# A change to a kernel

A Trainium2 kernel in Tile. Each change is traced through the code before it is run; then its result is given, and at the end why.

## The inputs

From the reference program:

~~~python
D_MODEL = 1024
BATCH = 1
SEQ = 512
DEPTH = 1
DEC_BATCH = 8
DEC_SEQ = 4
PAST_LEN = 4096
PAGE_SIZE = 128
D_CONV = D_MODEL
CONV_K = 31
D_RNN = 5 * D_MODEL // 4
RNN_HEADS = 16
RNN_HEAD_DIM = D_RNN // RNN_HEADS
RNN_CONV_K = 4
RG_C = 8.0
D_FF = 4 * D_MODEL
D_PLE = 256
LN_EPS = 1e-5
DN_ALPHA = (2.0 * DEPTH) ** 0.25
DN_BETA = (8.0 * DEPTH) ** -0.25
OFF_A_VAL = 0
OFF_A_GATE = OFF_A_VAL + D_CONV
OFF_B_X = OFF_A_GATE + D_CONV
OFF_B_GATE = OFF_B_X + D_RNN
OFF_G_A = OFF_B_GATE + D_RNN
OFF_G_B = OFF_G_A + D_MODEL
D_IN = OFF_G_B + D_MODEL
kernel_name = 'conformer_rglru_hybrid_step'
~~~

The reference program's inputs, by name, type and shape:

~~~text
x_prompt: float32 [1, 512, 1024]
x_sample: float32 [8, 4, 1024]
state_conv_a: float32 [1, 8, 30, 1024]
state_conv_b: float32 [1, 8, 3, 1280]
state_h: float32 [1, 8, 1280]
p_prompt: float32 [1, 1, 512, 256]
p_sample: float32 [1, 8, 4, 256]
w_in: float32 [1, 1024, 6656]
w_dw_a: float32 [1, 31, 1024]
b_dw_a: float32 [1, 1024]
ln_a_g: float32 [1, 1024]
ln_a_b: float32 [1, 1024]
w_proj_a: float32 [1, 1024, 1024]
w_dw_b: float32 [1, 4, 1280]
b_dw_b: float32 [1, 1280]
w_rg_a: float32 [1, 16, 80, 80]
b_rg_a: float32 [1, 16, 80]
w_rg_x: float32 [1, 16, 80, 80]
b_rg_x: float32 [1, 16, 80]
rg_lam: float32 [1, 1280]
w_proj_b: float32 [1, 1280, 1024]
w_out: float32 [1, 1024, 1024]
ln1_g: float32 [1, 1024]
ln1_b: float32 [1, 1024]
w_ff1: float32 [1, 1024, 4096]
w_ff2: float32 [1, 4096, 1024]
w_ple_gate: float32 [1, 1024, 1024]
w_ple_proj: float32 [1, 256, 1024]
ln2_g: float32 [1, 1024]
ln2_b: float32 [1, 1024]
~~~

## The kernel

This version passes the check below. Parts that the changes do not touch are left out, as marked.

~~~python
import bisect
from contextlib import ExitStack
import concourse.bass as bass
import concourse.tile as tile
from concourse import mybir
from concourse.masks import make_identity
from concourse._compat import with_exitstack
F32 = mybir.dt.float32
F32R = mybir.dt.float32r
AF = mybir.ActivationFunctionType
OP = mybir.AluOpType
AX = mybir.AxisListType
P = 128
SEQ, NB, NS = 512, 8, 4
T = SEQ + NB * NS
D, DR, DFF, DPLE = 1024, 1280, 4096, 256
HEADS, HD = 16, 80
CK, RK = 31, 4
EPS = 1e-5
ALPHA = 2.0 ** 0.25
PB = 256
HALVES = ((256, 288), (0, 256))
SLOTS = 71
RAW_BUFS = 3
SPLIT_BUFS = 4
LOAD_AHEAD = 4
HI_AHEAD = 3
LO_AHEAD = 2
LEAD = 1.0
CONV_FIRST = 18.0
CONV_STEP = 13.0
RG0_DUE = -0.5
LNA = 64
VARA = 68
HB_AT = (36.0, 48.0)
HB_STEP = (0.8, 0.8)
_PAR_A = ("b_dw_a", "ln_a_g", "ln_a_b", "ln1_g", "ln1_b")
_PAR_R = ("w_dw_b", "b_dw_b", "b_rg_a", "b_rg_x", "rg_lam", "state_h")
class Timed:
    def __init__(self, eng):
        self.eng, self.t = eng, 0.0
    def __getattr__(self, name):
        fn = getattr(self.eng, name)
        def call(out, *args, **kw):
            n = 1
            for d in (args[0] if name == "tensor_reduce" else out).shape[1:]:
                n *= d
            rate = {"reciprocal": 6.4, "tensor_copy": 0.55, "tensor_scalar": 0.6, "memset": 0.3}.get(name, 1.04)
            self.t += (0.02 if name == "memset" else 0.09) + n * rate / 1000.0
            return fn(out, *args, **kw)
        return call
@with_exitstack
def tile_hybrid_step(ctx: ExitStack, tc: tile.TileContext, I, O):
    nc = tc.nc
    ctx.enter_context(tc.manual_schedule())
    cpool = ctx.enter_context(tc.tile_pool(name="const", bufs=1))
    apool = ctx.enter_context(tc.tile_pool(name="act", bufs=SLOTS))
    wpool = ctx.enter_context(tc.tile_pool(name="wts", bufs=1))
    ppool = ctx.enter_context(tc.tile_pool(name="psum", bufs=1, space=bass.MemoryType.PSUM))
    def act(name, dt=F32):
        return apool.tile([P, T], dt, tag="act", name=name)
    def mm_psum(name):
        return ppool.tile([P, 1024], F32, tag="mm", name=name, bufs=3)
    def misc_psum(name):
        return ppool.tile([P, 512], F32, tag="misc", name=name, bufs=2)
    def tok(ps):
        return ps[:, PB:PB + T]
    def tokh(ps, h):
        o, n = HALVES[h]
        return ps[:, PB + o:PB + o + n]
    def cols(t, h):
        o, n = HALVES[h]
        return t[:, o:o + n]
    V, S, G = Timed(nc.vector), nc.scalar, nc.gpsimd
    pe = {"t": 0.0}
    ident = cpool.tile([P, P], F32, name="ident")
    make_identity(nc, ident)
    ones = cpool.tile([P, P], F32R, name="ones")
    eps_t = cpool.tile([P, 1], F32, name="eps_t")
    G.memset(eps_t, EPS)
    ones_f = cpool.tile([P, P], F32, name="ones_f")
    G.memset(ones_f, 1.0 / D)
    S.activation(ones, ones_f, AF.Copy)
    specs = []
    def w_spec(w, row0, nk, col0, ncol):
        src = w[row0:row0 + nk * P, col0:col0 + ncol].rearrange("(k p) m -> p k m", p=P)
        def load(raw):
            nc.sync.dma_start(raw[:, :nk * ncol].rearrange("p (k m) -> p k m", k=nk), src)
        specs.append((load, nk * ncol))
    KT_M0 = (0, 0, 1, 2, 3)
    KT_N = (2, 3, 3, 3, 2)
    KT_BASE = (0, 256, 640, 0, 384)
    def rg_spec(w, g, part):
        kts = (0, 1, 2) if part == 0 else (3, 4)
        used = sum(KT_N[k] for k in kts) * P
        def load(raw):
            G.memset(raw[:, :used], 0.0)
            for hh in range(8):
                lo_r, hi_r = hh * HD, hh * HD + HD
                for kt in kts:
                    a, b = max(lo_r, kt * P), min(hi_r, kt * P + P)
                    if a >= b:
                        continue
                    c0 = KT_BASE[kt] + hh * HD - KT_M0[kt] * P
                    nc.sync.dma_start(raw[a - kt * P:b - kt * P, c0:c0 + HD],
                                      w[g * 8 + hh, a - lo_r:b - lo_r, :])
        specs.append((load, used))
    raws, his, splits = {}, {}, {}
    state = {"next": 0, "loaded": 0, "hi": 0, "lo": 0, "done": 0}
    def load_raw():
        j = state["loaded"]
        raws[j] = wpool.tile([P, 1024], F32, tag="raw", name=f"raw{j}", bufs=RAW_BUFS)
        specs[j][0](raws[j])
        state["loaded"] += 1
    def split_hi():
        j = state["hi"]
        n = specs[j][1]
        his[j] = wpool.tile([P, 1024], F32R, tag="hi", name=f"hi{j}", bufs=SPLIT_BUFS)
        S.activation(his[j][:, :n], raws[j][:, :n], AF.Copy)
        state["hi"] += 1
    def split_lo():
        j = state["lo"]
        n = specs[j][1]
        lo = wpool.tile([P, 1024], F32R, tag="lo", name=f"lo{j}", bufs=SPLIT_BUFS)
        hi, raw = his.pop(j), raws.pop(j)
        V.tensor_sub(lo[:, :n], raw[:, :n], hi[:, :n].bitcast(F32))
        splits[j] = (hi, lo)
        state["lo"] += 1
    def advance(i):
        n = len(specs)
        while state["loaded"] < min(n, i + LOAD_AHEAD + 1):
            load_raw()
        while state["hi"] < min(n, i + HI_AHEAD + 1, state["done"] + SPLIT_BUFS):
            split_hi()
        while state["lo"] < min(state["hi"], i + LO_AHEAD + 1):
            split_lo()
    def next_chunk():
        i = state["next"]
        state["next"] += 1
        need(i)
        for fn in hooks.pop(i, ()):
            fn()
        if i:
            advance(i)
        return splits.pop(i)
    def done(n=1):
        state["done"] += n
        advance(state["next"] - 1)
    beside = []
    hooks = {}
    count = [0]
    def put(order, ready, fn, due=None):
        bisect.insort(beside, (order, count[0], pe["t"] + ready, order if due is None else due, fn))
        count[0] += 1
    def chain(order, ready, *lists, due=None):
        for k in range(max(len(q) for q in lists)):
            for q in lists:
                if k < len(q):
                    put(order, ready, q[k], due)
    def pop(ok):
        for i, it in enumerate(beside):
            if ok(it):
                del beside[i]
                it[4]()
                return True
        return False
    def need(chunk):
        while pop(lambda it: it[3] <= chunk):
            pass
    def fill(lead=None):
        while V.t < pe["t"] + (LEAD if lead is None else lead):
            if not pop(lambda it: it[2] <= pe["t"]):
                V.t = pe["t"]
                return
    def mm(ps, w, c0, a, start, stop, halves=(0, 1)):
        passes = ((w[0], a[0]), (w[0], a[1]), (w[1], a[0]))
        for pi, (ww, aa) in enumerate(passes):
            for h in halves:
                nc.tensor.matmul(tokh(ps, h), ww[:, c0:c0 + P], cols(aa, h),
                                 start=start and pi == 0, stop=stop and pi == 2)
                pe["t"] += HALVES[h][1] / 2400.0
    def plan(w, rows, col0, npair):
        for p in range(npair):
            for r in range(0, rows, 4 * P):
                w_spec(w, r, min(4, (rows - r) // P), col0 + 256 * p, 256)
    def pair(acts, mt0, evac, between=None, nkt=None):
        nkt = nkt or len(acts)
        pss = [mm_psum(f"ps{state['next']}_{j}") for j in range(2)]
        for k0 in range(0, nkt, 4):
            w = next_chunk()
            nk = min(4, nkt - k0)
            for j in range(2):
                for k in range(nk):
                    mm(pss[j], w, k * 256 + j * P, acts[k0 + k], k0 + k == 0, k0 + k == nkt - 1)
                if between is not None and k0 == 0:
                    between(j)
                fill()
                if k0 + nk == nkt:
                    evac(mt0 + j, pss[j], None)
            state["done"] += 1
    def quad_halves(acts, mt0, evac, between=None):
        nkt = len(acts)
        chunks = []
        nch = nkt // 4
        for h in range(2):
            for j in range(4):
                if h == 0 and j % 2 == 0:
                    for _ in range(nch):
                        chunks.append(next_chunk())
                ps = mm_psum(f"psq{state['next']}_{h}_{j}")
                for k in range(nkt):
                    mm(ps, chunks[(j // 2) * nch + k // 4], (k % 4) * 256 + (j % 2) * P, acts[k],
                       k == 0, k == nkt - 1, halves=(h,))
                fill()
                evac(mt0 + j, ps, h)
                if h == 1 and j % 2:
                    done(nch)
                if between is not None:
                    between(h, j)
    def split_act(src, name, hi_eng=None, lo_eng=None):
        hi, lo = act(name + "h", F32R), act(name + "l", F32R)
        S.activation(hi, src, AF.Copy)
        (lo_eng or V).tensor_sub(lo, src, hi.bitcast(F32))
        return hi, lo
    w_in = I["w_in"][0]
    for p in range(4):
        plan(w_in, D, 1024 + 256 * p, 1)
        plan(w_in, D, 256 * p, 1)
    plan(w_in, D, 2048, 3)
    plan(w_in, D, 3328, 3)
    def plan_rg(g):
        for w in ("w_rg_x", "w_rg_a"):
            for part in range(2):
                rg_spec(I[w][0], g, part)
    RG_AT = [len(specs)]
    plan_rg(0)
    plan(w_in, D, 2048 + 768, 2)
    plan(w_in, D, 3328 + 768, 2)
    RG_AT.append(len(specs))
    plan_rg(1)
    plan(w_in, D, 5632, 4)
    PROJ_B = len(specs)
    plan(I["w_proj_b"][0], DR, 0, 4)
    plan(w_in, D, 4608, 4)
    PROJ_A = len(specs)
    plan(I["w_proj_a"][0], D, 0, 4)
    OUT_AT = len(specs)
    plan(I["w_out"][0], D, 0, 4)
    for j in range(2):
        w_spec(I["w_ple_proj"][0], 0, 2, 512 * j, 512)
    plan(I["w_ple_gate"][0], D, 0, 4)
    ff_order = [(1, 0), (1, 1), (2, 0), (1, 2), (2, 1), (1, 3), (2, 2), (2, 3)]
    for kind, q in ff_order:
        if kind == 1:
            plan(I["w_ff1"][0], D, 1024 * q, 4)
        else:
            for p in range(4):
                for r in range(2):
                    w_spec(I["w_ff2"][0], 1024 * q + 512 * r, 4, 256 * p, 256)
    x = []
    x_raw = {}
    def load_x(cts):
        for ct in cts:
            x_raw[ct] = act(f"xr{ct}")
            nc.sync.dma_start(x_raw[ct], I["x"][P * ct:P * ct + P])
    def split_x(cts):
        for ct in cts:
            x.append(split_act(x_raw.pop(ct), f"x{ct}"))
    load_x([0])
    load_raw()
# ... lines 271 to 282 left out
    NA = CK + len(names_a)
    par_a = cpool.tile([P, NA, 8], F32, name="par_a")
    ctx_a = [apool.tile([P, 2, NB, CK - 1 + NS], F32, tag="act", name=f"ctx_a{j}") for j in range(4)]
    R_OFF = {"w_dw_b": 24, "b_dw_b": 28, "b_rg_a": 29, "b_rg_x": 30, "rg_lam": 31, "state_h": 32}
    NR_ = 40
    par_r = cpool.tile([P, NR_, 10], F32, name="par_r")
    ctx_b = cpool.tile([P, 10, NB, RK - 1 + NS], F32, name="ctx_b")
    c2 = cpool.tile([P, 10], F32, name="c2")
    nc4 = cpool.tile([P, 10], F32, name="nc4")
    hl = cpool.tile([P, 10, 1 + NB], F32, name="hl")
    def A(name, ct):
        j = CK + names_a.index(name)
        return par_a[:, j, ct:ct + 1]
    def R(name, ct, k=0):
        j = R_OFF[name] + k
        return par_r[:, j, ct:ct + 1]
    stage = {}
    def load_params():
        for t, n in ((par_a, "par_a"), (par_r, "par_r")):
            nc.sync.dma_start(t, I[n])
    def load_states():
        for j in range(4):
            stage[j] = act(f"sst{j}")
            nc.sync.dma_start(stage[j][:, :2 * NB * (CK - 1)].rearrange("p (c r) -> p c r", c=2),
                              I["state_a"][:, 2 * j:2 * j + 2])
    def place_states():
        G.tensor_copy(ctx_b[:, :, :, 0:RK - 1], par_r[:, 0:24, :].rearrange("p (b r) c -> p c b r", r=RK - 1))
        for j in range(4):
            S.activation(ctx_a[j][:, :, :, 0:CK - 1],
                         stage[j][:, :2 * NB * (CK - 1)].rearrange("p (c b r) -> p c b r", c=2, r=CK - 1), AF.Copy)
    def param_math():
        lam = par_r[:, R_OFF["rg_lam"], :]
        def small(n):
            return cpool.tile([P, 10], F32, name=n)
# ... lines 317 to 319 left out
        S.activation(e, al, AF.Exp, scale=-1.0)
        V.tensor_scalar(d, e, 2.0, None, op0=OP.add)
# ... lines 322 to 329 left out
        V.tensor_scalar(nl, nl, 0.0, None, op0=OP.max)
        V.scalar_tensor_tensor(s, s, 2.0, nl, op0=OP.mult, op1=OP.add)
        V.tensor_scalar(c2, s, 4.0, None, op0=OP.mult)
        V.tensor_scalar(nc4, s, -8.0, None, op0=OP.mult)
    class Norm:
        def __init__(self, name, tiles, total):
            self.n, self.t, self.total = name, tiles, total
            self.mu, self.rs = {}, {}
            self.v = None
            self.s2 = None
            self.sq = {}
        def mean_prep(self, h):
            if self.s2 is None:
                self.s2 = (act(self.n + "sh", F32R), act(self.n + "sl", F32R))
            S.activation(cols(self.s2[0], h), cols(self.total, h), AF.Copy)
            V.tensor_sub(cols(self.s2[1], h), cols(self.total, h), cols(self.s2[0], h).bitcast(F32))
        def _mm(self, pair_, h, nm):
            ps = misc_psum(self.n + nm + str(h))
            o, n = HALVES[h]
            for i in range(2):
                nc.tensor.matmul(ps[:, :n], ones, cols(pair_[i], h), start=i == 0, stop=i == 1)
            return ps[:, :n]
        def mean_mm(self, h):
            self.mu[h] = self._mm(self.s2, h, "mu")
        def center(self, h, ct):
            if self.v is None:
                self.v = act(self.n + "v")
            d = cols(self.t[ct], h)
            V.tensor_sub(d, d, self.mu[h])
            if ct == 0:
                S.activation(cols(self.v, h), d, AF.Square)
            else:
                if (ct, "sq") not in self.sq:
                    self.sq[ct, "sq"] = act(f"{self.n}sq{ct}")
                S.activation(cols(self.sq[ct, "sq"], h), d, AF.Square)
        def add_sq(self, h, ct):
            if ct:
                V.tensor_add(cols(self.v, h), cols(self.v, h), cols(self.sq[ct, "sq"], h))
        def var_prep(self, h):
            S.activation(cols(self.s2[0], h), cols(self.v, h), AF.Copy)
            V.tensor_sub(cols(self.s2[1], h), cols(self.v, h), cols(self.s2[0], h).bitcast(F32))
        def var_mm(self, h):
            ps = self._mm(self.s2, h, "va")
            S.activation(cols(self.v, h), ps, AF.Sqrt, bias=eps_t)
            V.reciprocal(cols(self.v, h), cols(self.v, h))
        def norm(self, h, ct, eng=None):
            d = cols(self.t[ct], h)
            (eng or V).tensor_mul(d, d, cols(self.v, h))
# ... lines 378 to 381 left out
    def evac_gate_a(mt, ps, h):
        sg[mt] = act(f"sg{mt}")
        S.activation(sg[mt], tok(ps), AF.Sigmoid)
# ... lines 385 to 395 left out
    def queue_conv_a(ct):
        def wk(k):
            return par_a[:, k, ct:ct + 1]
        prod = {}
        def products():
            for t in range(NS):
                if t % 2 == 0:
                    prod[t // 2] = apool.tile([P, NB, 2, CK], F32, tag="act", name=f"prod{ct}_{t}")
                G.tensor_mul(prod[t // 2][:, :, t % 2, :], ctx_a[ct // 2][:, ct % 2, :, t:t + CK],
                             par_a[:, 0:CK, ct].unsqueeze(1).to_broadcast([P, NB, CK]))
        def reduce(t):
            cv = conv_s[:, ct, :].rearrange("p (b t) -> p b t", t=NS)
            V.tensor_reduce(cv[:, :, 2 * t:2 * t + 2], prod[t], op=OP.add, axis=AX.X)
        def first():
            ca[ct] = act(f"ca{ct}")
            S.activation(ca[ct][:, :SEQ], u[ct][:, :SEQ], AF.Identity, scale=wk(CK - 1), bias=A("b_dw_a", ct))
            S.activation(ca[ct][:, SEQ:], conv_s[:, ct, :], AF.Identity, bias=A("b_dw_a", ct))
        def tap(k):
            s = CK - 1 - k
            V.scalar_tensor_tensor(ca[ct][:, s:SEQ], u[ct][:, :SEQ - s], wk(k), ca[ct][:, s:SEQ],
                                   op0=OP.mult, op1=OP.add)
        def last():
            if ct == 0:
                sum_a[0] = act("sum_a")
                V.tensor_copy(sum_a[0], ca[ct])
            else:
                G.tensor_add(sum_a[0], sum_a[0], ca[ct])
# ... lines 423 to 425 left out
        conv_steps.append((first, [lambda k=k: tap(k) for k in range(CK - 1)] + [last]))
# ... lines 427 to 430 left out
    conv_s = cpool.tile([P, 8, NB * NS], F32, name="conv_s")
    st_u = cpool.tile([P, 8, CK - 1], F32, name="st_u")
    def store_a():
        nc.sync.dma_start(O[2], st_u)
        for j in range(4):
            nc.sync.dma_start(O[5][:, 2 * j:2 * j + 2], ctx_a[j])
# ... lines 437 to 460 left out
        conv_b_steps.append([lambda k=k: conv_tap_b(mt, k) for k in range(RK - 1)]
                            + [lambda: put(dl + 2, 1.5, lambda: split_cb(mt))])
# ... lines 463 to 465 left out
    def split_cb(ct):
        hi = act(f"cb{ct}h", F32R)
        S.activation(hi, cb[ct], AF.Copy)
        def rest():
            lo = act(f"cb{ct}l", F32R)
            V.tensor_sub(lo, cb[ct], hi.bitcast(F32))
            cbs[ct] = (hi, lo)
        put(RG_AT[ct // 5] - 1, 1.0, rest)
    def conv_tap_b(ct, k):
        s = RK - 1 - k
        V.scalar_tensor_tensor(cb[ct][:, s:SEQ], bx[ct][:, :SEQ - s], par_r[:, R_OFF["w_dw_b"] + k, ct:ct + 1], cb[ct][:, s:SEQ],
                               op0=OP.mult, op1=OP.add)
    def conv_b(ct):
        cb[ct] = act(f"cb{ct}")
        S.activation(cb[ct][:, :SEQ], bx[ct][:, :SEQ], AF.Identity, scale=R("w_dw_b", ct, RK - 1),
                     bias=R("b_dw_b", ct))
    def conv_b_sample(c0):
        ws = R_OFF["w_dw_b"]
        acc_, t = (cpool.tile([P, 2, NB, NS], F32, tag=f"cbs{i}", name=f"cbs{i}_{c0}", bufs=1) for i in range(2))
# ... lines 485 to 492 left out
    tb = cpool.tile([P, 10, RK - 1], F32, name="tb")
    def store_b():
        nc.sync.dma_start(O[3], tb)
        nc.sync.dma_start(O[6], ctx_b)
    for p in range(3):
        pair(x, 2 * p, evac_bx)
    def evac_bgate(mt, ps, h):
        gate[mt] = act(f"gate{mt}")
        S.activation(gate[mt], tok(ps), AF.Gelu_apprx_tanh)
    for p in range(3):
        pair(x, 2 * p, evac_bgate)
    th, sq, aa, gg = ([None] * 10 for _ in range(4))
    def rg_group(g):
        b0 = 5 * g
        def prod(mt, w, isx):
            ps = mm_psum(f"rg{g}_{mt}_{isx}")
            kts = [k for k in range(5) if KT_M0[k] <= mt < KT_M0[k] + KT_N[k]]
            for k in kts:
                c0 = KT_BASE[k] + (mt - KT_M0[k]) * P
                mm(ps, w[0 if k < 3 else 1], c0, cbs[b0 + k], k == kts[0], k == kts[-1])
            ct = b0 + mt
            if not isx:
                th[ct] = act(f"th{ct}")
                S.activation(th[ct], tok(ps), AF.Sigmoid, bias=R("b_rg_a", ct))
            else:
                gg[ct] = act(f"gg{ct}")
                S.activation(gg[ct], tok(ps), AF.Sigmoid, bias=R("b_rg_x", ct))
                G.tensor_mul(gg[ct], gg[ct], cb[ct])
            fill()
        def decay_act(mt):
            ct = b0 + mt
            aa[ct] = act(f"aa{ct}")
            S.activation(aa[ct], th[ct], AF.Exp, scale=nc4[:, ct:ct + 1])
            S.activation(th[ct], th[ct], AF.Tanh, scale=c2[:, ct:ct + 1])
        def roots(mt):
            ct = b0 + mt
            sq[ct] = act(f"sq{ct}")
            S.activation(sq[ct], th[ct], AF.Sqrt)
        def finish(ct, dl, due):
            hi = act(f"hb{ct}h", F32R)
            S.activation(hi, gate[ct], AF.Copy)
            def rest():
                lo = act(f"hb{ct}l", F32R)
                V.tensor_sub(lo, gate[ct], hi.bitcast(F32))
                hb[ct] = (hi, lo)
            put(dl, 1.0, rest, due)
        def scan(mt, dl, due):
            ct = b0 + mt
            t8 = cpool.tile([P, NB], F32, tag="t8", name=f"t8_{ct}", bufs=2)
            a0 = aa[ct][:, SEQ::NS]
            def last():
                V.tensor_tensor_scan(sq[ct], aa[ct], gg[ct], 0.0, op0=OP.mult, op1=OP.add)
                G.tensor_copy(hl[:, ct, :], sq[ct][:, SEQ - 1::NS])
                G.tensor_mul(gate[ct], gate[ct], sq[ct])
                put(dl, 3.0, lambda: finish(ct, dl, due), due)
            return [
                lambda: V.scalar_tensor_tensor(aa[ct], aa[ct], 1.0, th[ct], op0=OP.add, op1=OP.mult),
                lambda: V.scalar_tensor_tensor(sq[ct], aa[ct], -2.0, sq[ct], op0=OP.add, op1=OP.mult),
                lambda: V.memset(sq[ct][:, 0:1], -1.0),
                lambda: V.tensor_scalar(aa[ct], aa[ct], -1.0, 1.0, op0=OP.mult, op1=OP.add),
                lambda: V.scalar_tensor_tensor(gg[ct], gg[ct], -1.0, sq[ct], op0=OP.mult, op1=OP.mult),
                lambda: V.tensor_mul(t8, a0, par_r[:, R_OFF["state_h"]:R_OFF["state_h"] + NB, ct]),
                lambda: V.tensor_add(gg[ct][:, SEQ::NS], gg[ct][:, SEQ::NS], t8),
                lambda: V.memset(a0, 0.0),
                last]
        for isx in (1, 0):
            w = [next_chunk(), next_chunk()]
            for mt in range(5):
                prod(mt, w, isx)
                if mt > 2:
                    done()
        for mt in range(5):
            decay_act(mt)
        for mt in range(5):
            roots(mt)
        for mts in ((0, 1), (2, 3), (4,)):
            dl = HB_AT[g] + mts[0] * HB_STEP[g]
            due = PROJ_B if g else RG_AT[1] + RG0_DUE
            chain(dl, 11.0 + 0.5 * mts[0], *[scan(mt, dl, due) for mt in mts], due=due)
    rg_group(0)
    for p in range(3, 5):
        pair(x, 2 * p, evac_bx)
    put(36, 6.0, store_b)
    for p in range(3, 5):
        pair(x, 2 * p, evac_bgate)
    rg_group(1)
    lna = Norm("lna", ca, None)
# ... lines 580 to 582 left out
        seq = [(h, ct) for ct in range(8) for h in range(2)]
        for i, (h, ct) in enumerate(seq):
# ... lines 585 to 592 left out
        S.activation(y, ca[ct], AF.Identity, scale=A("ln_a_g", ct), bias=A("ln_a_b", ct))
        S.activation(s, y, AF.Sigmoid)
        G.tensor_mul(y, y, s)
        def hi_part():
            hi = act(f"cas{ct}h", F32R)
            S.activation(hi, y, AF.Copy)
            def rest():
                lo = act(f"cas{ct}l", F32R)
                V.tensor_sub(lo, y, hi.bitcast(F32))
                cas[ct] = (hi, lo)
            put(PROJ_A - 0.2 + 0.02 * ct, 1.5, rest, PROJ_A + ct // 4)
        put(PROJ_A - 0.5 + 0.02 * ct, 3.5, hi_part, PROJ_A - 0.5 + ct // 4)
    def lna_mean():
        lna.total = sum_a[0]
        for h in range(2):
            lna.mean_prep(h)
    def lna_mean_mm():
        for h in range(2):
            lna.mean_mm(h)
        lna_center()
    def lna_var():
        for h in range(2):
            lna.var_prep(h)
    def lna_var_mm():
        for h in range(2):
            lna.var_mm(h)
        for ct in range(8):
            put(VARA + 1 + 0.02 * ct, 5.0, lambda ct=ct: lna_out(ct), PROJ_A - 0.8 + ct // 4)
    hooks.update({LNA: [lna_mean], LNA + 1: [lna_mean_mm], VARA: [lna_var], VARA + 1: [lna_var_mm]})
    sb = [None] * 8
    def evac_gb(mt, ps, h):
        sb[mt] = act(f"sb{mt}")
        S.activation(sb[mt], tok(ps), AF.Sigmoid)
    for p in range(4):
        pair(x, 2 * p, evac_gb)
    def evac_projb(mt, ps, h):
        V.tensor_mul(sb[mt], tok(ps), sb[mt])
# ... lines 630 to 634 left out
    def evac_ga(mt, ps, h):
        sa[mt] = act(f"sa{mt}")
        S.activation(sa[mt], tok(ps), AF.Sigmoid)
    for p in range(4):
        pair(x, 2 * p, evac_ga)
    mix = [None] * 8
    def evac_proja(mt, ps, h):
        V.tensor_mul(sa[mt], tok(ps), sa[mt])
        G.tensor_add(sa[mt], sa[mt], sb[mt])
        def hi_part():
            hi = act(f"mix{mt}h", F32R)
            S.activation(hi, sa[mt], AF.Copy)
            def rest():
                lo = act(f"mix{mt}l", F32R)
                V.tensor_sub(lo, sa[mt], hi.bitcast(F32))
                mix[mt] = (hi, lo)
            put(OUT_AT + mt // 4 - 0.5, 0.6, rest)
        put(OUT_AT + mt // 4 - 0.7, 1.5, hi_part)
    for p in range(4):
        pair(cas, 2 * p, evac_proja)
    cas = ca = None
    res = [None] * 8
    sum1 = act("sum1")
    def evac_out(mt, ps, h):
        hs = (0, 1) if h is None else (h,)
        if res[mt] is None:
            res[mt] = act(f"res{mt}")
        for hh in hs if h is not None else (None,):
            r = res[mt] if hh is None else cols(res[mt], hh)
            pp_ = tok(ps) if hh is None else tokh(ps, hh)
            xh = x[mt][0] if hh is None else cols(x[mt][0], hh)
            xl = x[mt][1] if hh is None else cols(x[mt][1], hh)
            st = sum1 if hh is None else cols(sum1, hh)
            V.scalar_tensor_tensor(r, xh.bitcast(F32), ALPHA, pp_, op0=OP.mult, op1=OP.add)
            V.scalar_tensor_tensor(r, xl.bitcast(F32), ALPHA, r, op0=OP.mult, op1=OP.add)
            if mt == 0:
                G.tensor_copy(st, r)
            else:
                V.tensor_add(st, st, r)
    pin = []
    p_raw = [act(f"pr{t}") for t in range(2)]
    for t in range(2):
        nc.sync.dma_start(p_raw[t], I["p"][P * t:P * t + P])
    pair(mix, 0, evac_out, nkt=8)
    pair(mix, 2, evac_out)
    for t in range(2):
        pin.append(split_act(p_raw[t], f"p{t}"))
    ln1 = Norm("ln1", res, sum1)
    x1 = [(act(f"x1h{c}", F32R), act(f"x1l{c}", F32R)) for c in range(8)]
    def center(n, h, cts):
        for ct in cts:
            n.center(h, ct)
            if ct:
                n.add_sq(h, ct - 1)
        if cts[-1] == 7:
            n.add_sq(h, 7)
    def between1(h, j):
        if h == 0 and j == 3:
            ln1.mean_prep(0)
        if h == 1 and j == 0:
            ln1.mean_mm(0)
            center(ln1, 0, range(0, 3))
        if h == 1 and j == 1:
            center(ln1, 0, range(3, 6))
        if h == 1 and j == 2:
            center(ln1, 0, range(6, 8))
            ln1.var_prep(0)
    quad_halves(mix, 4, evac_out, between1)
    ln1.var_mm(0)
    ln1.mean_prep(1)
    def finish1(h):
        def lo(ct):
            V.tensor_sub(cols(x1[ct][1], h), cols(res[ct], h), cols(x1[ct][0], h).bitcast(F32))
        for ct in range(8):
            ln1.norm(h, ct)
            r = cols(res[ct], h)
            S.activation(r, r, AF.Identity, scale=A("ln1_g", ct), bias=A("ln1_b", ct))
            S.activation(cols(x1[ct][0], h), r, AF.Copy)
            if ct > 1:
                lo(ct - 2)
        lo(6)
        lo(7)
    pp = [None] * 8
    for j in range(2):
        w = next_chunk()
        for c in range(4):
            ps = mm_psum(f"pps{j}_{c}")
            for k in range(2):
                mm(ps, w, k * 512 + c * P, pin[k], k == 0, k == 1)
            if j == 0 and c == 0:
                finish1(0)
                ln1.mean_mm(1)
            if j == 0 and c == 2:
                center(ln1, 1, range(8))
                ln1.var_prep(1)
            pp[4 * j + c] = act(f"pp{4 * j + c}")
            S.activation(pp[4 * j + c], tok(ps), AF.Copy)
        done()
    acc = [act(f"acc{c}") for c in range(8)]
    def evac_ple(mt, ps, h):
        sel = (lambda q: q) if h is None else (lambda q: cols(q, h))
        a = sel(acc[mt])
        S.activation(a, tok(ps) if h is None else tokh(ps, h), AF.Sigmoid)
        V.tensor_mul(a, a, sel(pp[mt]))
        for part in x1[mt]:
            V.scalar_tensor_tensor(a, sel(part).bitcast(F32), ALPHA, a, op0=OP.mult, op1=OP.add)
    def between2(h, j):
        if h == 0 and j == 0:
            ln1.var_mm(1)
            finish1(1)
    quad_halves(x1, 0, evac_ple, between2)
    for p in range(2, 4):
        pair(x1, 2 * p, evac_ple)
    res = pp = None
    hid = {}
    def evac_ff1(q):
        hid[q] = [None] * 8
        def f(mt, ps, h):
            t = act(f"ff{q}_{mt}")
            S.activation(t, tok(ps), AF.Relu)
            S.activation(t, t, AF.Square)
            hid[q][mt] = split_act(t, f"hid{q}_{mt}")
        return f
    def evac_ff2(mt, ps, h):
        a = acc[mt] if h is None else cols(acc[mt], h)
        V.tensor_add(a, a, tok(ps) if h is None else tokh(ps, h))
    yp = O[0]
    ys = O[1]
    rows = {}
    stats = {}
    def turn(ps, t, cts, c0):
        nr = P if t < 4 else 32
        for ct in cts:
            nc.tensor.transpose(ps[:nr, c0 + P * (ct % 4):c0 + P * (ct % 4) + P],
                                acc[ct][:, P * t:P * t + nr], ident)
        return ps[:nr, c0:c0 + 512]
    def row_stats(t, j, ps):
        nr = P if t < 4 else 32
        if t not in stats:
            stats[t] = (cpool.tile([P, 2, 6], F32, tag="bn", name=f"bn{t}", bufs=3),
                        cpool.tile([P, 2], F32, tag="mv", name=f"mv{t}", bufs=3))
        V.bn_stats(stats[t][0][:nr, j, :], ps)
    def row_scale(t):
        nr = P if t < 4 else 32
        bn, mv = stats[t]
        V.bn_aggr(mv[:nr], bn[:nr])
        S.activation(mv[:nr, 1:2], mv[:nr, 1:2], AF.Sqrt, bias=eps_t[:nr])
        V.reciprocal(mv[:nr, 1:2], mv[:nr, 1:2])
    def row_out(t, j, ps):
        nr = P if t < 4 else 32
        mv = stats[t][1]
        c = slice(512 * j, 512 * j + 512)
        y = act(f"y{t}_{j}")[:nr, :512]
        V.scalar_tensor_tensor(y, ps, mv[:nr, 0:1], rows["g"][:nr, c], op0=OP.subtract, op1=OP.mult)
        V.scalar_tensor_tensor(y, y, mv[:nr, 1:2], rows["b"][:nr, c], op0=OP.mult, op1=OP.add)
        nc.sync.dma_start((yp[P * t:P * t + P] if t < 4 else ys)[:, c], y)
    def tile_out(t):
        ps = mm_psum(f"yo{t}")
        parts = [turn(ps, t, range(4 * j, 4 * j + 4), 512 * j) for j in range(2)]
        for j in range(2):
            row_stats(t, j, parts[j])
        row_scale(t)
        for j in range(2):
            row_out(t, j, parts[j])
    early = {}
    def between3(h, j):
        if h == 0 and j == 0:
            for nm in ("g", "b"):
                rows[nm] = wpool.tile([P, D], F32, tag="raw", name=f"rows_{nm}", bufs=RAW_BUFS)
                nc.sync.dma_start(rows[nm], I["ln2_" + nm].to_broadcast([P, D]))
        if h == 0 and j == 2:
            for t in (0, 1):
                early[t] = turn(misc_psum(f"ye{t}"), t, range(4), 0)
        if h == 1 and j < 3:
            tile_out((4, 2, 3)[j])
    for kind, q in ff_order:
        if kind == 1:
            e = evac_ff1(q)
            for p in range(4):
                pair(x1, 2 * p, e)
        elif q < 3:
            for p in range(4):
                pair(hid[q], 2 * p, evac_ff2)
            hid[q] = None
        else:
            for p in range(2):
                pair(hid[q], 2 * p, evac_ff2)
            quad_halves(hid[q], 4, evac_ff2, between3)
    for t in (0, 1):
        row_stats(t, 0, early[t])
    ps = mm_psum("yo01")
    late = [turn(ps, t, range(4, 8), 512 * t) for t in (0, 1)]
    for t in (0, 1):
        row_stats(t, 1, late[t])
        row_scale(t)
    for t in (0, 1):
        row_out(t, 0, early[t])
        row_out(t, 1, late[t])
_WEIGHTS = ("w_in", "w_proj_a", "w_rg_a", "w_rg_x", "w_proj_b", "w_out", "w_ff1", "w_ff2", "w_ple_gate",
            "w_ple_proj")
_OUTS = [(SEQ, D), (NB * NS, D), (P, 8, CK - 1), (P, 10, RK - 1), (P, 10, 1 + NB),
         (P, 8, NB, CK - 1 + NS), (P, 10, NB, RK - 1 + NS)]
def layout(inputs):
    import numpy as np
    n = {k: np.asarray(v) for k, v in inputs.items()}
    def per_channel(names, d):
        rows = np.concatenate([n[k].reshape(-1, d) for k in names])
        return rows.reshape(-1, d // P, P).transpose(2, 0, 1)
    out = {k: n[k] for k in _WEIGHTS}
    out["x"] = np.concatenate([n["x_prompt"].reshape(SEQ, D), n["x_sample"].reshape(-1, D)]).T
    out["p"] = np.concatenate([n["p_prompt"].reshape(SEQ, DPLE), n["p_sample"].reshape(-1, DPLE)]).T
    out["par_a"] = per_channel(("w_dw_a",) + _PAR_A, D)
    out["par_r"] = per_channel(("state_conv_b",) + _PAR_R, DR)
    out["state_a"] = n["state_conv_a"].reshape(NB * (CK - 1), 8, P).transpose(2, 1, 0)
    out["ln2_g"], out["ln2_b"] = n["ln2_g"], n["ln2_b"]
    return {k: np.ascontiguousarray(v) for k, v in out.items()}
def unlay(o):
    import numpy as np
    def rows(a, d):
        return np.ascontiguousarray(a.reshape(P, d // P, -1).transpose(2, 1, 0).reshape(-1, d))
    y, ys, ap, bp, h, as_, bs = o
    return (y.reshape(1, SEQ, D), ys.reshape(NB, NS, D), rows(ap, D)[None, None], rows(bp, DR)[None, None],
            rows(h[:, :, 0:1], DR)[None],
            rows(as_[..., NS:], D).reshape(1, NB, CK - 1, D), rows(bs[..., NS:], DR).reshape(1, NB, RK - 1, DR),
            rows(h[:, :, 1:], DR)[None])
def kernel(**inputs):
    import numpy as _np
# ... lines 862 to 865 left out
    for name, a in layout(inputs).items():
        arrays[f"in_{name}_dram"] = a
        ins[name] = nc.dram_tensor(f"in_{name}_dram", a.shape, F32, kind="ExternalInput").ap()
    outs = [nc.dram_tensor(f"out_{i}_dram", s, F32, kind="ExternalOutput").ap() for i, s in enumerate(_OUTS)]
# ... lines 870 to 874 left out
~~~

## The check

Each version is built for the chip and then run in the instruction-level simulator with its race detector on. The run must end, and the outputs must be finite and agree with the reference within bounds. A version can fail by a data race, a semaphore race, a deadlock, NaN or inf, wrong values, a read of memory that it has not written, or a refusal by the build. The simulator fills memory that was never written with NaN and refuses most reads of bytes that still belong to an earlier tile. Tile gives a tile its slot at its first write; tiles of one tag take their slots in the order in which the code first writes them, while other ready work may be reordered; a deadlock over slots is found when the kernel is built.

## Change 1, to the kernel above

~~~diff
--- before.py
+++ after.py
@@ -29,13 +29,18 @@
 LEAD = 1.0
 CONV_FIRST = 18.0
 CONV_STEP = 13.0
-RG0_DUE = -0.5
+RG0_DUE = 2
+DECAY_LATE = ((0, 0), (0, 1))
 LNA = 64
 VARA = 68
 HB_AT = (36.0, 48.0)
 HB_STEP = (0.8, 0.8)
 _PAR_A = ("b_dw_a", "ln_a_g", "ln_a_b", "ln1_g", "ln1_b")
 _PAR_R = ("w_dw_b", "b_dw_b", "b_rg_a", "b_rg_x", "rg_lam", "state_h")
+KT_M0 = (0, 0, 1, 2, 3)
+KT_N = (2, 3, 3, 3, 2)
+KT_BASE = (0, 256, 640, 1024, 1408)
+RG_COLS = (0, 1024, 1664)
 class Timed:
     def __init__(self, eng):
         self.eng, self.t = eng, 0.0
@@ -87,50 +92,47 @@
         def load(raw):
             nc.sync.dma_start(raw[:, :nk * ncol].rearrange("p (k m) -> p k m", k=nk), src)
         specs.append((load, nk * ncol))
-    KT_M0 = (0, 0, 1, 2, 3)
-    KT_N = (2, 3, 3, 3, 2)
-    KT_BASE = (0, 256, 640, 0, 384)
-    def rg_spec(w, g, part):
-        kts = (0, 1, 2) if part == 0 else (3, 4)
-        used = sum(KT_N[k] for k in kts) * P
-        def load(raw):
-            G.memset(raw[:, :used], 0.0)
-            for hh in range(8):
-                lo_r, hi_r = hh * HD, hh * HD + HD
-                for kt in kts:
-                    a, b = max(lo_r, kt * P), min(hi_r, kt * P + P)
-                    if a >= b:
-                        continue
-                    c0 = KT_BASE[kt] + hh * HD - KT_M0[kt] * P
-                    nc.sync.dma_start(raw[a - kt * P:b - kt * P, c0:c0 + HD],
-                                      w[g * 8 + hh, a - lo_r:b - lo_r, :])
-        specs.append((load, used))
-    raws, his, splits = {}, {}, {}
+    def rg_spec(g, gate_, part):
+        src = I["w_rg"][g, gate_, :, RG_COLS[part]:RG_COLS[part + 1]]
+        n = RG_COLS[part + 1] - RG_COLS[part]
+        specs.append((lambda raw: nc.sync.dma_start(raw[:, :n], src), n))
+    raws, his, splits, held = {}, {}, {}, set()
     state = {"next": 0, "loaded": 0, "hi": 0, "lo": 0, "done": 0}
     def load_raw():
         j = state["loaded"]
         raws[j] = wpool.tile([P, 1024], F32, tag="raw", name=f"raw{j}", bufs=RAW_BUFS)
         specs[j][0](raws[j])
         state["loaded"] += 1
+    def parts(j, tag):
+        if j in held:
+            return [act(f"{tag}{j}_{i}", F32R)[:, :512] for i in range(2)]
+        return [wpool.tile([P, 1024], F32R, tag=tag, name=f"{tag}{j}", bufs=SPLIT_BUFS)[:, :specs[j][1]]]
+    def pieces(j, ts):
+        w = specs[j][1] // len(ts)
+        return [(t, raws[j][:, i * w:i * w + w]) for i, t in enumerate(ts)]
     def split_hi():
         j = state["hi"]
-        n = specs[j][1]
-        his[j] = wpool.tile([P, 1024], F32R, tag="hi", name=f"hi{j}", bufs=SPLIT_BUFS)
-        S.activation(his[j][:, :n], raws[j][:, :n], AF.Copy)
+        his[j] = parts(j, "hi")
+        for t, raw in pieces(j, his[j]):
+            S.activation(t, raw, AF.Copy)
         state["hi"] += 1
     def split_lo():
         j = state["lo"]
-        n = specs[j][1]
-        lo = wpool.tile([P, 1024], F32R, tag="lo", name=f"lo{j}", bufs=SPLIT_BUFS)
-        hi, raw = his.pop(j), raws.pop(j)
-        V.tensor_sub(lo[:, :n], raw[:, :n], hi[:, :n].bitcast(F32))
+        lo, hi = parts(j, "lo"), his.pop(j)
+        for (t, raw), th_ in zip(pieces(j, lo), hi):
+            V.tensor_sub(t, raw, th_.bitcast(F32))
+        raws.pop(j)
         splits[j] = (hi, lo)
         state["lo"] += 1
+    def in_buffers(j):
+        return j - sum(1 for k in held if k < j)
+    def may_split(j):
+        return j in held or in_buffers(j) < in_buffers(state["done"]) + SPLIT_BUFS
     def advance(i):
         n = len(specs)
         while state["loaded"] < min(n, i + LOAD_AHEAD + 1):
             load_raw()
-        while state["hi"] < min(n, i + HI_AHEAD + 1, state["done"] + SPLIT_BUFS):
+        while state["hi"] < min(n, i + HI_AHEAD + 1) and may_split(state["hi"]):
             split_hi()
         while state["lo"] < min(state["hi"], i + LO_AHEAD + 1):
             split_lo()
@@ -148,6 +150,7 @@
         advance(state["next"] - 1)
     beside = []
     hooks = {}
+    after = []
     count = [0]
     def put(order, ready, fn, due=None):
         bisect.insort(beside, (order, count[0], pe["t"] + ready, order if due is None else due, fn))
@@ -175,8 +178,9 @@
     def mm(ps, w, c0, a, start, stop, halves=(0, 1)):
         passes = ((w[0], a[0]), (w[0], a[1]), (w[1], a[0]))
         for pi, (ww, aa) in enumerate(passes):
+            c = c0 % 512 if len(ww) > 1 else c0
             for h in halves:
-                nc.tensor.matmul(tokh(ps, h), ww[:, c0:c0 + P], cols(aa, h),
+                nc.tensor.matmul(tokh(ps, h), ww[c0 // 512 if len(ww) > 1 else 0][:, c:c + P], cols(aa, h),
                                  start=start and pi == 0, stop=stop and pi == 2)
                 pe["t"] += HALVES[h][1] / 2400.0
     def plan(w, rows, col0, npair):
@@ -198,12 +202,16 @@
                 if k0 + nk == nkt:
                     evac(mt0 + j, pss[j], None)
             state["done"] += 1
-    def quad_halves(acts, mt0, evac, between=None):
+        fns = after[:]
+        after.clear()
+        for fn in fns:
+            fn()
+    def by_halves(acts, mt0, nmt, evac, between=None):
         nkt = len(acts)
         chunks = []
         nch = nkt // 4
         for h in range(2):
-            for j in range(4):
+            for j in range(nmt):
                 if h == 0 and j % 2 == 0:
                     for _ in range(nch):
                         chunks.append(next_chunk())
@@ -229,9 +237,9 @@
     plan(w_in, D, 2048, 3)
     plan(w_in, D, 3328, 3)
     def plan_rg(g):
-        for w in ("w_rg_x", "w_rg_a"):
+        for gate_ in range(2):
             for part in range(2):
-                rg_spec(I[w][0], g, part)
+                rg_spec(g, gate_, part)
     RG_AT = [len(specs)]
     plan_rg(0)
     plan(w_in, D, 2048 + 768, 2)
@@ -246,8 +254,10 @@
     plan(I["w_proj_a"][0], D, 0, 4)
     OUT_AT = len(specs)
     plan(I["w_out"][0], D, 0, 4)
+    held.update(range(OUT_AT + 4, OUT_AT + 8))
     for j in range(2):
         w_spec(I["w_ple_proj"][0], 0, 2, 512 * j, 512)
+    held.update(range(len(specs) + 4, len(specs) + 8))
     plan(I["w_ple_gate"][0], D, 0, 4)
     ff_order = [(1, 0), (1, 1), (2, 0), (1, 2), (2, 1), (1, 3), (2, 2), (2, 3)]
     for kind, q in ff_order:
@@ -257,6 +267,7 @@
             for p in range(4):
                 for r in range(2):
                     w_spec(I["w_ff2"][0], 1024 * q + 512 * r, 4, 256 * p, 256)
+    held.update(range(len(specs) - 4, len(specs)))
     x = []
     x_raw = {}
     def load_x(cts):
@@ -508,7 +519,7 @@
             ps = mm_psum(f"rg{g}_{mt}_{isx}")
             kts = [k for k in range(5) if KT_M0[k] <= mt < KT_M0[k] + KT_N[k]]
             for k in kts:
-                c0 = KT_BASE[k] + (mt - KT_M0[k]) * P
+                c0 = KT_BASE[k] - RG_COLS[k > 2] + (mt - KT_M0[k]) * P
                 mm(ps, w[0 if k < 3 else 1], c0, cbs[b0 + k], k == kts[0], k == kts[-1])
             ct = b0 + mt
             if not isx:
@@ -561,13 +572,21 @@
                 prod(mt, w, isx)
                 if mt > 2:
                     done()
-        for mt in range(5):
-            decay_act(mt)
-        for mt in range(5):
-            roots(mt)
+        seq = [None] * DECAY_LATE[g][0] + [lambda: [decay_act(mt) for mt in range(5)]] + [None] * DECAY_LATE[g][1] + [
+            lambda: [roots(mt) for mt in range(5)], lambda: scans(g, scan)]
+        def run(q):
+            while q:
+                fn = q.pop(0)
+                if fn is None:
+                    after.append(lambda: run(q))
+                    return
+                fn()
+        run(seq)
+    def scans(g, scan):
         for mts in ((0, 1), (2, 3), (4,)):
+            b0 = 5 * g
             dl = HB_AT[g] + mts[0] * HB_STEP[g]
-            due = PROJ_B if g else RG_AT[1] + RG0_DUE
+            due = PROJ_B + (b0 + mts[0]) // 4 if g else RG_AT[1] + RG0_DUE
             chain(dl, 11.0 + 0.5 * mts[0], *[scan(mt, dl, due) for mt in mts], due=due)
     rg_group(0)
     for p in range(3, 5):
@@ -655,28 +674,22 @@
     cas = ca = None
     res = [None] * 8
     sum1 = act("sum1")
+    x_raw.update({mt: act(f"xres{mt}") for mt in range(8)})
+    for mt in range(8):
+        nc.sync.dma_start(x_raw[mt], I["x"][P * mt:P * mt + P])
     def evac_out(mt, ps, h):
-        hs = (0, 1) if h is None else (h,)
         if res[mt] is None:
             res[mt] = act(f"res{mt}")
-        for hh in hs if h is not None else (None,):
-            r = res[mt] if hh is None else cols(res[mt], hh)
-            pp_ = tok(ps) if hh is None else tokh(ps, hh)
-            xh = x[mt][0] if hh is None else cols(x[mt][0], hh)
-            xl = x[mt][1] if hh is None else cols(x[mt][1], hh)
-            st = sum1 if hh is None else cols(sum1, hh)
-            V.scalar_tensor_tensor(r, xh.bitcast(F32), ALPHA, pp_, op0=OP.mult, op1=OP.add)
-            V.scalar_tensor_tensor(r, xl.bitcast(F32), ALPHA, r, op0=OP.mult, op1=OP.add)
-            if mt == 0:
-                G.tensor_copy(st, r)
-            else:
-                V.tensor_add(st, st, r)
+        r, st = cols(res[mt], h), cols(sum1, h)
+        V.scalar_tensor_tensor(r, cols(x_raw[mt], h), ALPHA, tokh(ps, h), op0=OP.mult, op1=OP.add)
+        if mt == 0:
+            G.tensor_copy(st, r)
+        else:
+            V.tensor_add(st, st, r)
     pin = []
     p_raw = [act(f"pr{t}") for t in range(2)]
     for t in range(2):
         nc.sync.dma_start(p_raw[t], I["p"][P * t:P * t + P])
-    pair(mix, 0, evac_out, nkt=8)
-    pair(mix, 2, evac_out)
     for t in range(2):
         pin.append(split_act(p_raw[t], f"p{t}"))
     ln1 = Norm("ln1", res, sum1)
@@ -688,32 +701,34 @@
                 n.add_sq(h, ct - 1)
         if cts[-1] == 7:
             n.add_sq(h, 7)
-    def between1(h, j):
-        if h == 0 and j == 3:
-            ln1.mean_prep(0)
-        if h == 1 and j == 0:
-            ln1.mean_mm(0)
-            center(ln1, 0, range(0, 3))
-        if h == 1 and j == 1:
-            center(ln1, 0, range(3, 6))
-        if h == 1 and j == 2:
-            center(ln1, 0, range(6, 8))
-            ln1.var_prep(0)
-    quad_halves(mix, 4, evac_out, between1)
-    ln1.var_mm(0)
-    ln1.mean_prep(1)
-    def finish1(h):
+    def finish1(h, cts):
         def lo(ct):
             V.tensor_sub(cols(x1[ct][1], h), cols(res[ct], h), cols(x1[ct][0], h).bitcast(F32))
-        for ct in range(8):
+        for ct in cts:
             ln1.norm(h, ct)
             r = cols(res[ct], h)
             S.activation(r, r, AF.Identity, scale=A("ln1_g", ct), bias=A("ln1_b", ct))
             S.activation(cols(x1[ct][0], h), r, AF.Copy)
-            if ct > 1:
-                lo(ct - 2)
-        lo(6)
-        lo(7)
+            if ct > cts[0]:
+                lo(ct - 1)
+        lo(cts[-1])
+    def between1(h, j):
+        if h == 0 and j == 7:
+            ln1.mean_prep(0)
+        if h == 1:
+            if j == 0:
+                ln1.mean_mm(0)
+            if j < 3:
+                center(ln1, 0, ((0, 1, 2), (3, 4, 5), (6, 7))[j])
+            if j == 2:
+                ln1.var_prep(0)
+            if j == 3:
+                ln1.var_mm(0)
+            if j in (4, 5):
+                finish1(0, range(4 * j - 16, 4 * j - 12))
+            if j == 7:
+                ln1.mean_prep(1)
+    by_halves(mix, 0, 8, evac_out, between1)
     pp = [None] * 8
     for j in range(2):
         w = next_chunk()
@@ -721,30 +736,29 @@
             ps = mm_psum(f"pps{j}_{c}")
             for k in range(2):
                 mm(ps, w, k * 512 + c * P, pin[k], k == 0, k == 1)
-            if j == 0 and c == 0:
-                finish1(0)
+            i = 4 * j + c
+            pp[i] = act(f"pp{i}")
+            S.activation(pp[i], tok(ps), AF.Copy)
+            if i == 1:
                 ln1.mean_mm(1)
-            if j == 0 and c == 2:
-                center(ln1, 1, range(8))
+            if 1 <= i < 5:
+                center(ln1, 1, (2 * i - 2, 2 * i - 1))
+            if i == 4:
                 ln1.var_prep(1)
-            pp[4 * j + c] = act(f"pp{4 * j + c}")
-            S.activation(pp[4 * j + c], tok(ps), AF.Copy)
+            if i == 6:
+                ln1.var_mm(1)
         done()
+    finish1(1, range(4))
     acc = [act(f"acc{c}") for c in range(8)]
     def evac_ple(mt, ps, h):
-        sel = (lambda q: q) if h is None else (lambda q: cols(q, h))
-        a = sel(acc[mt])
-        S.activation(a, tok(ps) if h is None else tokh(ps, h), AF.Sigmoid)
-        V.tensor_mul(a, a, sel(pp[mt]))
-        for part in x1[mt]:
-            V.scalar_tensor_tensor(a, sel(part).bitcast(F32), ALPHA, a, op0=OP.mult, op1=OP.add)
+        a = cols(acc[mt], h)
+        S.activation(a, tokh(ps, h), AF.Sigmoid)
+        V.tensor_mul(a, a, cols(pp[mt], h))
+        V.scalar_tensor_tensor(a, cols(res[mt], h), ALPHA, a, op0=OP.mult, op1=OP.add)
     def between2(h, j):
         if h == 0 and j == 0:
-            ln1.var_mm(1)
-            finish1(1)
-    quad_halves(x1, 0, evac_ple, between2)
-    for p in range(2, 4):
-        pair(x1, 2 * p, evac_ple)
+            finish1(1, range(4, 8))
+    by_halves(x1, 0, 8, evac_ple, between2)
     res = pp = None
     hid = {}
     def evac_ff1(q):
@@ -768,32 +782,42 @@
             nc.tensor.transpose(ps[:nr, c0 + P * (ct % 4):c0 + P * (ct % 4) + P],
                                 acc[ct][:, P * t:P * t + nr], ident)
         return ps[:nr, c0:c0 + 512]
+    def span(ps, t, a, b):
+        return ps[:P if t < 4 else 32, a:b]
     def row_stats(t, j, ps):
         nr = P if t < 4 else 32
         if t not in stats:
-            stats[t] = (cpool.tile([P, 2, 6], F32, tag="bn", name=f"bn{t}", bufs=3),
+            stats[t] = (cpool.tile([P, 3, 6], F32, tag="bn", name=f"bn{t}", bufs=3),
                         cpool.tile([P, 2], F32, tag="mv", name=f"mv{t}", bufs=3))
         V.bn_stats(stats[t][0][:nr, j, :], ps)
-    def row_scale(t):
+    def row_scale(t, n):
         nr = P if t < 4 else 32
         bn, mv = stats[t]
-        V.bn_aggr(mv[:nr], bn[:nr])
+        V.bn_aggr(mv[:nr], bn[:nr, 0:n])
         S.activation(mv[:nr, 1:2], mv[:nr, 1:2], AF.Sqrt, bias=eps_t[:nr])
         V.reciprocal(mv[:nr, 1:2], mv[:nr, 1:2])
-    def row_out(t, j, ps):
+    def row_out(t, j, ps, beside_vector=False):
         nr = P if t < 4 else 32
-        mv = stats[t][1]
+        mean, scale = stats[t][1][:nr, 0:1], stats[t][1][:nr, 1:2]
         c = slice(512 * j, 512 * j + 512)
+        g, b = rows["g"][:nr, c], rows["b"][:nr, c]
         y = act(f"y{t}_{j}")[:nr, :512]
-        V.scalar_tensor_tensor(y, ps, mv[:nr, 0:1], rows["g"][:nr, c], op0=OP.subtract, op1=OP.mult)
-        V.scalar_tensor_tensor(y, y, mv[:nr, 1:2], rows["b"][:nr, c], op0=OP.mult, op1=OP.add)
+        if beside_vector:
+            shift = cpool.tile([P, 1], F32, name=f"shift{t}")
+            V.scalar_tensor_tensor(shift[:nr], mean, -1.0, scale, op0=OP.mult, op1=OP.mult)
+            S.activation(y, ps, AF.Identity, scale=scale, bias=shift[:nr])
+            G.tensor_mul(y, y, g)
+            G.tensor_add(y, y, b)
+        else:
+            V.scalar_tensor_tensor(y, ps, mean, g, op0=OP.subtract, op1=OP.mult)
+            V.scalar_tensor_tensor(y, y, scale, b, op0=OP.mult, op1=OP.add)
         nc.sync.dma_start((yp[P * t:P * t + P] if t < 4 else ys)[:, c], y)
     def tile_out(t):
         ps = mm_psum(f"yo{t}")
         parts = [turn(ps, t, range(4 * j, 4 * j + 4), 512 * j) for j in range(2)]
         for j in range(2):
             row_stats(t, j, parts[j])
-        row_scale(t)
+        row_scale(t, 2)
         for j in range(2):
             row_out(t, j, parts[j])
     early = {}
@@ -802,11 +826,12 @@
             for nm in ("g", "b"):
                 rows[nm] = wpool.tile([P, D], F32, tag="raw", name=f"rows_{nm}", bufs=RAW_BUFS)
                 nc.sync.dma_start(rows[nm], I["ln2_" + nm].to_broadcast([P, D]))
-        if h == 0 and j == 2:
+        if h == 1 and j in (1, 3, 5):
+            tile_out((4, 2, 3)[j // 2])
+        if h == 1 and j == 4:
             for t in (0, 1):
                 early[t] = turn(misc_psum(f"ye{t}"), t, range(4), 0)
-        if h == 1 and j < 3:
-            tile_out((4, 2, 3)[j])
+                row_stats(t, 0, early[t])
     for kind, q in ff_order:
         if kind == 1:
             e = evac_ff1(q)
@@ -817,20 +842,19 @@
                 pair(hid[q], 2 * p, evac_ff2)
             hid[q] = None
         else:
-            for p in range(2):
-                pair(hid[q], 2 * p, evac_ff2)
-            quad_halves(hid[q], 4, evac_ff2, between3)
+            by_halves(hid[q], 0, 8, evac_ff2, between3)
+    ps = mm_psum("yo01")
+    for cts in (range(4, 7), range(7, 8)):
+        for t in (0, 1):
+            turn(ps, t, cts, 512 * t)
+            row_stats(t, cts[0] // 3, span(ps, t, 512 * t + P * (cts[0] - 4), 512 * t + P * (cts[-1] - 3)))
     for t in (0, 1):
-        row_stats(t, 0, early[t])
-    ps = mm_psum("yo01")
-    late = [turn(ps, t, range(4, 8), 512 * t) for t in (0, 1)]
-    for t in (0, 1):
-        row_stats(t, 1, late[t])
-        row_scale(t)
-    for t in (0, 1):
-        row_out(t, 0, early[t])
-        row_out(t, 1, late[t])
-_WEIGHTS = ("w_in", "w_proj_a", "w_rg_a", "w_rg_x", "w_proj_b", "w_out", "w_ff1", "w_ff2", "w_ple_gate",
+        row_scale(t, 3)
+    row_out(0, 0, early[0], True)
+    row_out(0, 1, span(ps, 0, 0, 512))
+    row_out(1, 0, early[1])
+    row_out(1, 1, span(ps, 1, 512, 1024))
+_WEIGHTS = ("w_in", "w_proj_a", "w_proj_b", "w_out", "w_ff1", "w_ff2", "w_ple_gate",
             "w_ple_proj")
 _OUTS = [(SEQ, D), (NB * NS, D), (P, 8, CK - 1), (P, 10, RK - 1), (P, 10, 1 + NB),
          (P, 8, NB, CK - 1 + NS), (P, 10, NB, RK - 1 + NS)]
@@ -846,6 +870,14 @@
     out["par_a"] = per_channel(("w_dw_a",) + _PAR_A, D)
     out["par_r"] = per_channel(("state_conv_b",) + _PAR_R, DR)
     out["state_a"] = n["state_conv_a"].reshape(NB * (CK - 1), 8, P).transpose(2, 1, 0)
+    rg = out["w_rg"] = np.zeros((2, 2, P, RG_COLS[-1]), np.float32)
+    for i, k in enumerate(("w_rg_x", "w_rg_a")):
+        for h in range(HEADS):
+            g, r0, r1 = h // 8, h % 8 * HD, h % 8 * HD + HD
+            for kt in range(r0 // P, (r1 - 1) // P + 1):
+                a, b = max(r0, kt * P), min(r1, kt * P + P)
+                c = KT_BASE[kt] + r0 - KT_M0[kt] * P
+                rg[g, i, a - kt * P:b - kt * P, c:c + HD] = n[k].reshape(HEADS, HD, HD)[h, a - r0:b - r0]
     out["ln2_g"], out["ln2_b"] = n["ln2_g"], n["ln2_b"]
     return {k: np.ascontiguousarray(v) for k, v in out.items()}
 def unlay(o):
~~~

### Trace

**Step 1. The diff, hunk by hunk.**
- Constants: `RG0_DUE` goes from -0.5 to 2, `DECAY_LATE` is added, and the `KT_*` tables move to module level with a width of 1664 columns.
- `rg_spec`: a memset plus many small DMAs become one DMA from the new input `w_rg`.
- `held`, `parts`, `pieces`: split weights are now lists. Held chunks go to tag "act" as two 512-column tiles per part, others to "hi"/"lo" (4 buffers).
- `may_split` replaces the `done + SPLIT_BUFS` bound.
- `mm`: indexes the list by `c0 // 512`.
- `pair` runs `after`. `quad_halves` becomes `by_halves` with `nmt`.
- Held: the last 4 chunks of `w_out`, of `w_ple_gate` and of all specs.
- `rg_group`/`scans`: due values change.
- `evac_out`: x is reloaded into `xres*`.
- ln1: centre, variance and finish are redistributed.
- `evac_ple`: reads `res` instead of `x1` parts.
- Tail: bn tiles become [P, 3, 6], `row_out` gains an ACT/Pool path, `between3` has new trip numbers, and the last FF2 block is one `by_halves` of 8.
- `layout`: builds `w_rg`.

**Step 2. Are the gate weights the same numbers?** Part 0 takes columns 0..1024, part 1 takes 1024..1664 (640 wide). In `prod`, for k = 3, mt = 2: 1024 - 1024 + 0 = 0. For k = 4, mt = 4: 1408 - 1024 + 128 = 512, ending at 640. `layout` fills the rest with zeros and writes head blocks at `KT_BASE[kt] + r0 - KT_M0[kt] * P`, the old formula. The order x, a matches `isx in (1, 0)`. `w_rg` is in the dict that `kernel` iterates. The numbers agree.

**Step 3. Does `mm` index the held tiles rightly?** In `by_halves`, c0 = (k % 4) * 256 + (j % 2) * 128, at most 896. For 896: tile 1, column 384, ending at 512. `pieces` gives w = 1024 // 2 = 512. A non-held list has length one and uses c0 directly. Sound.

**Step 4. Are the hb operands defined before their matmuls?** Group 1 due values are PROJ_B + 1, + 1, + 2 for b0 + mts[0] = 5, 7, 9. The first `pair(hb, ...)` takes acts 4..7 after `next_chunk` of PROJ_B + 1 and acts 8, 9 after PROJ_B + 2. `need` pops everything due by then, and `finish` and `rest` re-enter with the same `due`. ct 5..8 arrive by PROJ_B + 1, ct 9 by PROJ_B + 2. Group 0 is due two chunks into the later w_in work, well before PROJ_B. Both `DECAY_LATE` entries are zero, so `run` goes straight through.

**Step 5. ln1 in halves.** At h = 0, j = 7 all of `sum1` half 0 is written, then `mean_prep(0)`. At h = 1: mean j = 0, centre j = 0..2, variance j = 2, 3, finish j = 4, 5. Half 1: `mean_prep` at j = 7, mean at i = 1, centre i = 1..4, `var_prep` i = 4, `var_mm` i = 6, then finish 0..3, and 4..7 inside `between2` at h = 0, j = 0. x1 half 1 is read only at h = 1. `res` holds the normalised value when `evac_ple` reads it. The order holds.

**Step 6. Tail transposes.** `tokh` half 0 is tokens 256..543, so tiles 4, 2, 3 need only half 0 of `acc`, complete before h = 1. `early` at h = 1, j = 4 reads acc 0..3, written in trips 0..3. Late groups use stats indices 4 // 3 = 1 and 7 // 3 = 2, and three entries fit. Their spans of 384 and 128 columns lean on `bn_aggr` weighting by count; the Trainium skill does not say. `shift` = -mean * scale is written before ACT reads it, and Pool touches only SBUF there.

**Step 7. Do `rows_g` and `rows_b` still find "raw" slots?** They are first written at `if h == 0 and j == 0`, tag "raw", 3 buffers, and stay live until the last `row_out`. Let n = len(specs). The last block has 8 chunks, n-8..n-1. At j = 0 `by_halves` calls `next_chunk` twice (nch = 2), so the last `advance` has i = n-7:
- loads: `i + LOAD_AHEAD + 1` = n-2, so raws up to n-3;
- hi: up to n-4;
- lo: up to n-5.

Raws n-4 and n-3 are therefore live, and n-2 and n-1 are not loaded. In the earlier version this block had 4 chunks, so at the same point i = n-3 and every raw was loaded and split; the rows came last in the tag. That is no longer so.

The order of first writes in "raw" is now n-4, n-3, `rows_g`, `rows_b`, n-2, n-1.

**Step 8. Continue by hand.** `rows_g` takes the third slot. `rows_b` needs raw n-4 released, which happens after lo(n-4).

At j = 2, `next_chunk` i = n-6 emits load(n-2), hi(n-3), lo(n-4). hi(n-3) has its raw, and lo(n-4) has raw and hi. If later work may proceed past the waiting DMA, raw n-4 is freed and `rows_b` gets its slot. The slots now hold n-3, `rows_g`, `rows_b`. load(n-2) waits for raw n-3, released by lo(n-3).

Next, i = n-5 emits load(n-1), then `split_hi` for n-2, then `split_lo` for n-3. Can lo(n-3) run before hi(n-2)? By the "lo"/"hi" pools it could, since those are separate tags. But `held.update(range(len(specs) - 4, len(specs)))` contains n-3 and n-2, and `parts` takes both from `act(...)`, one tag. Tiles of one tag are first written in code order, so lo(n-3) comes after hi(n-2).

The cycle:
- hi(n-2) reads raw n-2, so waits for load(n-2);
- load(n-2) waits for the slot of raw n-3;
- that slot is freed by lo(n-3);
- lo(n-3) is first written after hi(n-2) in tag "act".

Can another raw slot free up? The rows are read only in `row_out`, first from `tile_out` at h = 1, whose matmuls follow all of h = 0 and need chunks n-2 and n-1. No.

**Step 9. Could an ordering rule loosen this?** If instructions were placed strictly in code order, `rows_b` would already wait at step 8 for lo(n-4), emitted later; that is stuck earlier still. Both readings end the same way, and free "act" slots do not help.

**Step 10. Remaining places.** The other held groups have no rows in "raw": at `advance(i)` lo is done to i + 1, so raws i+2, i+3, i+4 fill exactly three slots. bn order 4, 2, 0, 1, 3 with three buffers reuses slots after their `bn_aggr`. The full "act" count cannot be formed with parts left out.

**Step 11. Weighing.** The slot cycle among load(n-2), hi(n-2) and lo(n-3), with the two `rows` tiles pinning two of three "raw" slots, is met on every schedule and would be found at build. The unequal bn groups are only a possible value question and come later. The forecast is a deadlock over slots.

Verdict before the run: it deadlocks (chance of passing: 6 in 100).

### Result

The version deadlocked.

~~~text
DeadlockException: Deadlock detected!
Tile raw160_10299 (needed by I-10300, InstDMACopy from kernel.py::93) is waiting for a slot of tag 'raw' of pool 'wts' (bufs=3); all of that tag's slots are held by raw159_10235, rows_b_10271, rows_g_10269.
If the tiles on a line above must be live at the same time, raise bufs= for their tag or give some of them another tag.
  line 902, in kernel: with tile.TileContext(nc) as tc:
~~~

## Trying a fix

Steps 7 and 8 found it: with 162 chunks, `raw160` is load(n-2), I-10300, and `raw159` is raw n-3, held beside `rows_g` and `rows_b`. The repair must write both rows after the last `split_lo`; `between3` can do so without more space.

~~~diff
--- before.py
+++ after.py
@@ -823,5 +823,5 @@
     early = {}
     def between3(h, j):
-        if h == 0 and j == 0:
+        if h == 0 and j == 4:
             for nm in ("g", "b"):
                 rows[nm] = wpool.tile([P, D], F32, tag="raw", name=f"rows_{nm}", bufs=RAW_BUFS)
~~~

By trip 4 of half 0, `next_chunk` has run for n-3, so `advance` has emitted every load, `split_hi` and `split_lo`; the rows come last in tag "raw" and pin nothing that a load needs. Their first reader, `tile_out` at h = 1, j = 1, still follows. No tile is added. Faults that the build stop hid, such as the unequal `bn_stats` groups or a race, remain possible, but none is evident in the printed lines. Chance of passing: 77 in 100.

The patched version passed the check.

The check passes, so the slot cycle is gone and no second fault showed; the patched version was not run on a chip. The patch cures the fault. "must write both rows after the last `split_lo`" is too strict: by the code, trip 2 of half 0 would do, since load(n-1) is emitted by then; that variant was not run. The patch gives up issuing the row loads at trip 0, and the other hunks remain unproven singly.

## Why change 1 failed

The stated Tile behaviour decides it: tiles of one tag are first written in code order, so `rows_g` and `rows_b` took two of the three "raw" slots ahead of raws n-2 and n-1. The third, held by raw n-3, is freed only by lo(n-3), which tag "act" puts behind hi(n-2), and hi(n-2) needs raw n-2. The message names the holders of the "raw" slots; the "act" order is read from the code. Before the change the last block had four chunks; after its first two `next_chunk` calls, every chunk was loaded and split, so the rows came last.

On a chip. The build stops while the instructions are being ordered, so no program exists and nothing reaches a chip.

The trace in hindsight. The forecast was right, and steps 7 and 8 decided it.

Step 4, "two chunks into the later w_in work": `RG_AT[1] + RG0_DUE` is 42, the third of group 1's gate chunks (40 to 43); w_in resumes at 44. Its order before `PROJ_B`, 52, still holds. The same step's "Both `DECAY_LATE` entries are zero" is false too: group 1 has (0, 1), so its `roots` and `scans` wait in `after` until the end of the next `pair`. By the printed plan that pair takes chunks 44 and 45, so they still run before `PROJ_B`.

Step 10, "fill exactly three slots": in the two earlier held blocks this is false. `may_split` holds back chunks 88 and 98 until the first `done` at h = 1, so four raws (88 to 91, and 98 to 101) are requested for three slots and the last load waits. That wait ends, because the matmuls up to that `done` need none of those raws.

Step 4 also rests on a `pair(hb, ...)` call that is left out. The message shows `rows_b` holding a slot, so step 9's strict order did not occur. The patched version keeps the unequal `bn_stats` spans and passes, which settles step 6's doubt for the simulator.

To carry over. When long-lived tiles share a tag with prefetched ones, list that tag's first writes in code order at the borrowing point. Then check that the slots left over can be freed for every later tile of the tag that is needed before the borrowers are released.
